# A change to a kernel

A Trainium2 kernel in Tile for eight cores. Each change is traced through the code before it is run; then its result is given, and at the end why.

## The inputs

From the reference program:

~~~python
D_MODEL = 2048
BATCH = 1
SEQ = 512
DEPTH = 1
CONV_WIDTH = D_MODEL // 2
CONV_KERNEL = 31
ATTN_WIDTH = D_MODEL - CONV_WIDTH
N_HEADS = 16
HEAD_DIM = ATTN_WIDTH // N_HEADS
MIX_WIDTH = CONV_WIDTH + ATTN_WIDTH
DILATED_PATTERNS = ((128, 1), (512, 4), (2048, 16))
SPLITS = (CONV_WIDTH, CONV_WIDTH, CONV_WIDTH, ATTN_WIDTH, ATTN_WIDTH, ATTN_WIDTH, ATTN_WIDTH)
IN_WIDTH = sum(SPLITS)
SPLIT_POINTS = tuple(int(i) for i in np.cumsum(SPLITS)[:-1])
RMS_EPS = 1e-6
LN_EPS = 1e-5
MASK_VALUE = -1e30
kernel_name = "hybrid_conformer_conv_dilated_attn"
_drawn_inputs = setup_float32
def setup_float32(seed: int = 0) -> dict:
    key = jax.random.key(0)
    ks = jax.random.split(key, 13)
    f32 = jnp.float32
    nrm = lambda k, shape, scale: jax.random.normal(k, shape, f32) * scale
    return {
        "x": nrm(ks[0], (BATCH, SEQ, D_MODEL), 1.0),
        "norm_g": 1.0 + nrm(ks[1], (DEPTH, D_MODEL), 0.02),
        "w_in": nrm(ks[2], (DEPTH, D_MODEL, IN_WIDTH), D_MODEL ** -0.5),
        "conv_w": nrm(ks[3], (DEPTH, CONV_KERNEL, CONV_WIDTH), CONV_KERNEL ** -0.5),
        "conv_b": nrm(ks[4], (DEPTH, CONV_WIDTH), 0.01),
        "conv_norm_g": 1.0 + nrm(ks[5], (DEPTH, CONV_WIDTH), 0.02),
        "conv_norm_b": nrm(ks[6], (DEPTH, CONV_WIDTH), 0.01),
        "conv_pw_w": nrm(ks[7], (DEPTH, CONV_WIDTH, CONV_WIDTH), CONV_WIDTH ** -0.5),
        "conv_pw_b": nrm(ks[8], (DEPTH, CONV_WIDTH), 0.01),
        "q_norm_g": 1.0 + nrm(ks[9], (DEPTH, HEAD_DIM), 0.02),
        "k_norm_g": 1.0 + nrm(ks[10], (DEPTH, HEAD_DIM), 0.02),
        "w_out": nrm(ks[11], (DEPTH, MIX_WIDTH, D_MODEL), MIX_WIDTH ** -0.5),
    }
def setup_float32(seed=0):
    import zlib
    import numpy as np
    out = dict(_drawn_inputs(seed))
    spreads = {}
    factors = {'norm_g': 6.809,
     'conv_b': 36.335,
     'conv_norm_g': 33.959,
     'conv_norm_b': 64.0,
     'conv_pw_b': 52.396,
     'q_norm_g': 8.0,
     'k_norm_g': 8.0}
    for name, (base, spread) in spreads.items():
        noise = np.random.default_rng([zlib.crc32(name.encode()), seed]).standard_normal(out[name].shape)
        drawn = base * np.exp(spread * noise) if base else spread * noise
        out[name] = jnp.asarray(drawn.astype(out[name].dtype))
    for name, factor in factors.items():
        out[name] = (out[name] * factor).astype(out[name].dtype)
    return out
def setup_inputs():
    return {k: jnp.asarray(v).astype(jnp.bfloat16) for k, v in setup_float32(0).items()}
~~~

## The kernel

This version passes the check below.

~~~python
import ml_dtypes
import numpy as np
from concourse import mybir
import concourse.bass as bass
from concourse.kernels.custom_comms.operand import get_peer_info
from concourse.libnrt import PhysicalAddress, logical_to_physical_core_id
BF = mybir.dt.bfloat16
F32 = mybir.dt.float32
ACT = mybir.ActivationFunctionType
ALU = mybir.AluOpType
GROUPS = [list(range(8))]
ORDER = (
    "val1:P: glu1:P: zv:D: bg10:P: zg:D: tg:A: bg11:P: up:D: ag10:P: us32:D: us12:A: us21:D: us23:D: us01:A: us13:D: "
    "ag11:P: us30:D: us33:D: us20:A: us31:D: us00:D: us02:A: us10:D: q00:P:4 q03:P: us03:D: us22:D: us11:D: zsb:D: "
    "conv:P:5 zsa:D: ttb:A: tta:A: sga:D: q01:P: cv:D: bc_sga:P: q02:P: sgb:D: bc_c:P: q20:P:6 q23:P: sq0:A: red0:D: "
    "q21:P: m20:D: rp0:P: mu:P:7 q22:P: dd:D: q30:P:0 q33:P: zk0:D: dsq:A: zn0:D: sq2:A: T0:P:1 var:P:2 qkT0:A: "
    "q10:P:3 q13:P: ve:D: red2:D: lr:P: m22:D: q11:P: rp2:P: lrb:D: lrp:P:5 S0:P:74 q12:P: l1:D: q31:P: mx00:D: "
    "sq1:A: l2:P: mx01:D: zk2:A: q32:P: red1:D: ex00:A: v00:P:1 m21:D: zn2:D: ex01:A: v01:P: rp1:P: rl00:D: sq3:A: "
    "dl00:D: rl01:D: T2:P:2 dl01:D: P00:P:5 vt0:A: v10:P:7 red3:D: zk1:A: l3:D: P01:P:4 v20:P:6 qkT2:A: m23:D: "
    "zn1:D: tl:A: v21:P: pt00:A: T1:P:1 pt01:A: v11:P: un:D: qkT1:A: O0:P:2 S1:P:35 vt1:D: S2:P:41 yb0:D: pw0:P:7 "
    "mx11:D: bc_yb0:P: rp3:P: mx20:D: ex11:A: pw1:P: mx21:D: ex20:A: pw2:P:2 rl11:D: mx10:D: pw3:P: ex21:A: y10:D: "
    "v30:P:5 ya0:D: ex10:A: y11:D: bc_ya0:P: v31:P: ya1:D: pob0:P:4 zn3:D: vt3:A: bc_ya1:P: zk3:D: dl11:D: rl20:D: "
    "rl10:D: T3:P:1 dl10:D: P11:P:3 dl20:D: qkT3:A: P10:P:7 rl21:D: P20:P:2 dl21:D: pt11:A: S3:P:50 pt10:A: "
    "poa00:P:4 pt20:A: mx31:D: poa30:P:1 mx30:D: ex31:A: P21:P:3 O1:P:7 poa01:P:4 ex30:A: rl31:D: poa11:P:2 dl31:D: "
    "fin0:D: pt21:A: P31:P:0 yb1:D: bc_o0:P: rl30:D: poa10:P:2 bc_yb1:P: dl30:D: pt31:A: vt2:D: P30:P:5 O2:P:4 "
    "pt30:A: poa20:P:3 yb2:D: bc_yb2:P: O3:P:7 pob1:P:2 yb3:D: bc_yb3:P: poa21:P:3 fin1:D: pob2:P:3 bc_o1:P: "
    "poa31:P:1 fin2:D: pob3:P:1 bc_o2:P: fin3:D: bc_o3:P:"
).split()
def input_shard_spec():
    all8 = ("core_a", "core_b", "hbm")
    return {
        "x": (None, None, all8),
        "norm_g": (None, all8),
        "conv_w": (None, None, all8),
        "conv_b": (None, all8),
        "w_out": (None, None, all8),
    }
def _mask_table():
    i = np.arange(128)[:, None]
    xx = np.arange(512)[None, :]
    d = i + 384 - xx
    c = ((d >= 0) & (d <= 128)).astype(np.float64)
    c += (d >= 0) & (d % 4 == 0)
    c += (d >= 0) & (d % 16 == 0)
    return np.where(c > 0, -np.log(np.maximum(c, 1.0)), 1e30).astype(np.float32)
def kernel(tc, ins, outs):
    nc = tc.nc
    x = ins["x"][0]
    w_in = ins["w_in"][0].rearrange("(r k p) (s c) -> p k r s c", k=2, p=128, s=7)
    out = outs[0][0]
    mask_d = nc.inline_tensor(_mask_table(), name="mask_tab")
    with tc.sbuf_pool(name="sb", bufs=1) as sb, tc.psum_pool(name="ps", bufs=1) as ps:
        def T(shape, dt, name):
            return sb.tile(shape, dt, name=name)
        def PK(shape, name, bank):
            return ps.tile(shape, F32, name=name, tag=f"k{bank}")
        def after(inst, dep):
            tc.add_manual_dep(inst.ins, dep.ins.name,
                              mybir.DependencyInfo(mybir.DependencyClass.Sync, mybir.DependencyReason.DATA))
            return inst
        h_all = [[T([128, 8, 256], BF, f"h_all{kt}{th}") for th in range(2)] for kt in range(2)]
        ss_all = T([128, 8, 4], F32, "ss_all")
        c_all = T([128, 8, 64], BF, "c_all")
        sga_all = T([128, 8, 64], BF, "sga_all")
        yb_all = [T([128, 8, 128], BF, f"yb_all{b}") for b in range(4)]
        ya_all = [T([128, 4, 8, 64], BF, f"ya_all{i}") for i in range(2)]
        o_all = [h_all[0][0], h_all[0][1], h_all[1][0], h_all[1][1]]
        shared = [t[:] for t in (*h_all[0], *h_all[1], ss_all, c_all, sga_all, *yb_all, *ya_all)]
        x_t = T([128, 4, 256], BF, "x_t")
        ident = T([128, 128], BF, "ident")
        identf_t = T([128, 160], F32, "identf_t")
        stage_g = T([2, 128], BF, "stage_g")
        stage_c = T([32, 128], BF, "stage_c")
        stage = T([32, 128], BF, "stage")
        g2 = T([128, 2, 64], BF, "g2")
        w_val, w_glu, w_bg, w_ag = (T([128, 2, 8, 128], BF, f"w_{n}") for n in ("val", "glu", "bg", "ag"))
        w_qkv = T([128, 2, 8, 384], BF, "w_qkv")
        w_pw = T([128, 8, 1024], BF, "w_pw")
        w_o = T([128, 16, 256], BF, "w_o")
        mask = T([128, 512], F32, "mask")
        warm = T([128, 512], BF, "warm")
        nc.vector.memset(ident[:], 0.0)
        nc.vector.memset(warm[:], 0.0)
        neghalf = T([128, 8], F32, "neghalf")
        nc.vector.memset(neghalf[:], -0.5)
        with tc.collective(replica_groups=GROUPS, shared_outs=shared, sems=20) as cc, tc.manual_schedule():
            sem_i = [0]
            done, done_o = cc.sems[18:20]
            bc_inc = nc.gpsimd.remote_dma_broadcast_local_sem_inc
            held = []
            def bcast(dst, src, **kw):
                s = cc.sems[sem_i[0]]
                sem_i[0] += 1
                inc = cc.remote_dma_broadcast_einops(dst, src, remote_sem=s, local_sem=done, **kw)
                if held:
                    cc.wait_inc(done, bc_inc, acquire_for_writing=[held.pop()])
                held.append(src)
                cc.wait_inc(s, inc, acquire=[dst])
            pid = nc.sync.partition_id()
            for hf in range(2):
                nc.scalar.dma_start(out=x_t[:, 2 * hf:2 * hf + 2, :],
                                    in_=x[hf * 256:(hf + 1) * 256, :].rearrange("(t p) c -> p t c", p=128))
            nc.scalar.dma_start(out=stage_g[:], in_=ins["norm_g"][0].rearrange("(r c) -> r c", c=128))
            nc.gpsimd.affine_select(out=ident[:], in_=ident[:], compare_op=ALU.not_equal, fill=1.0, base=0,
                                    pattern=[[-1, 128]], channel_multiplier=1)
            act_first = T([128, 8], F32, "act_first")
            nc.scalar.activation(act_first[:], neghalf[:], ACT.Tanh)
            nc.vector.memset(stage_c[:], 0.0)
            onesk = T([128, 128], BF, "onesk")
            nc.vector.memset(onesk[:], 1.0 / 1024.0)
            up = T([128, 546], BF, "up")
            nc.vector.memset(up[:, 0:32], 0.0)
            nc.vector.memset(up[:, 544:546], 0.0)
            def load_w(dst, s, kt, dep=None, r0=0, r1=8):
                i = nc.sync.dma_start(out=dst, in_=w_in[:, kt, r0:r1, s, bass.ds(pid * 128, 128)])
                if dep is not None:
                    after(i, dep)
                return i
            load_w(w_val[:, 0], 0, 0)
            load_w(w_glu[:, 0, 0:4], 1, 0, None, 0, 4)
            identf = identf_t[:, 0:128]
            rep32 = identf_t[:, 128:160]
            nc.vector.tensor_copy(identf, ident[:])
            nc.vector.tensor_reduce(rep32, ident[:].rearrange("p (s m) -> p m s", s=4), mybir.AxisListType.X, ALU.add)
            def warmup(n):
                wp = PK([128, 512], "wp", 0)
                for i in range(n):
                    nc.tensor.matmul(wp[:], warm[:, 0:128], warm[:], start=True, stop=True)
            warmup(5)
            gps = PK([128, 2], "gps", 3)
            gv = T([128, 2], F32, "gv")
            hps = {}
            hs = {}
            def transp(kt, th):
                hp = hps[kt, th] = PK([128, 256], f"hp{kt}{th}", (4, 5, 6, 7)[2 * kt + th])
                for j in range(2):
                    nc.tensor.matmul(hp[:, j * 128:(j + 1) * 128], x_t[:, 2 * th + j, kt * 128:(kt + 1) * 128], ident[:],
                                     start=True, stop=True)
            def h_evict(kt, th, eng):
                h_ = hs[kt, th] = T([128, 256], BF, f"hs{kt}{th}")
                if eng == "v":
                    i = nc.vector.tensor_scalar(h_[:], hps[kt, th][:], gv[:, kt:kt + 1], None, ALU.mult)
                else:
                    i = nc.scalar.activation(h_[:], hps[kt, th][:], ACT.Identity, scale=gv[:, kt:kt + 1])
                return i
            def h_send(kt, th):
                bcast(h_all[kt][th][:], hs[kt, th][:], repeat="R p t -> S p R t")
                return cc.last_trigger
            transp(0, 0)
            nc.tensor.matmul(gps[:], stage_g[:], ident[0:2, 0:2], start=True, stop=True)
            nc.vector.tensor_copy(gv[:], gps[:])
            transp(0, 1)
            h_evict(0, 0, "v")
            h_send(0, 0)
            e01 = h_evict(0, 1, "s")
            h_send(0, 1)
            load_w(w_glu[:, 0, 4:8], 1, 0, e01, 4, 8)
            for r0 in (0, 4):
                load_w(w_bg[:, 0, r0:r0 + 4], 6, 0, None, r0, r0 + 4)
            load_w(w_ag[:, 0], 2, 0)
            load_w(w_val[:, 1], 0, 1)
            nc.sync.dma_start(out=stage_c[0:31, :], in_=ins["conv_w"][0])
            row = 0
            rows = {}
            for nm, n in (("conv_norm_g", 8), ("conv_norm_b", 8), ("conv_pw_b", 8), ("conv_b", 1)):
                nc.sync.dma_start(out=stage[row:row + n, :], in_=ins[nm][0].rearrange("(r c) -> r c", c=128))
                rows[nm] = (row, row + n)
                row += n
            nrow = row
            transp(1, 0)
            transp(1, 1)
            ssp = T([128, 4], F32, "ssp")
            junk = T([128, 256], F32, "junk")
            for t in range(4):
                nc.scalar.activation(junk[:], x_t[:, t, :], ACT.Square, accum_out=ssp[:, t:t + 1])
            bcast(ss_all[:], ssp[:], repeat="R p t -> S p R t")
            warmup(7)
            def proj(z, w, kt, ths=(0, 1), rs=range(8)):
                i = None
                for th in ths:
                    for r in rs:
                        i = nc.tensor.matmul(z[:, th * 256:(th + 1) * 256], w[:, kt, r, :], h_all[kt][th][:, r, :],
                                             start=(kt == 0 and th == 0 and r == 0), stop=(kt == 1 and r == 7),
                                             skip_group_check=True)
                return i
            z_val = PK([128, 512], "z_val", 0)
            z_glu = PK([128, 512], "z_glu", 1)
            z_bg = PK([128, 512], "z_bg", 2)
            z_ag = PK([128, 512], "z_ag", 3)
            m0 = proj(z_val, w_val, 0, (0,), range(1))
            for r in range(1, 8):
                nc.tensor.matmul(z_val[:, 0:256], w_val[:, 0, r, :], h_all[0][0][:, r, :], start=False, stop=False,
                                 skip_group_check=True)
            after(h_evict(1, 0, "v"), m0)
            h_send(1, 0)
            e11 = h_evict(1, 1, "v")
            h_send(1, 1)
            load_w(w_glu[:, 1, 0:4], 1, 1, e11, 0, 4)
            load_w(w_glu[:, 1, 4:8], 1, 1, None, 4, 8)
            load_w(w_bg[:, 1], 6, 1)
            load_w(w_ag[:, 1], 2, 1)
            for kt in range(2):
                for r0 in (0, 4):
                    for sec in range(2):
                        load_w(w_qkv[:, kt, r0:r0 + 4, sec * 128:(sec + 1) * 128], 3 + sec, kt, None, r0, r0 + 4)
            for j, nm in enumerate(("q_norm_g", "k_norm_g")):
                nc.sync.dma_start(out=g2[:, j, :], in_=ins[nm][0:1, :].broadcast_to([128, 64]))
            for kt in range(2):
                load_w(w_qkv[:, kt, :, 256:384], 5, kt)
            proj(z_glu, w_glu, 0, (0,), range(4))
            proj(z_val, w_val, 0, (1,))
            proj(z_glu, w_glu, 0, (1,), range(4))
            proj(z_glu, w_glu, 0, (0, 1), range(4, 8))
            msx = T([128, 4], F32, "msx")
            nc.vector.tensor_reduce(msx[:], ss_all[:].rearrange("p r t -> p t r"), mybir.AxisListType.X, ALU.add)
            nc.vector.tensor_scalar(msx[:], msx[:], 1.0 / 2048.0, 1e-6, ALU.mult, ALU.add)
            rstd = T([128, 4], F32, "rstd")
            nc.gpsimd.tensor_tensor(rstd[:], msx[:], neghalf[:, 0:4], ALU.pow)
            epsx = T([128, 4], F32, "epsx")
            nc.vector.tensor_scalar(epsx[:], msx[:], 1e-6, None, ALU.mult)
            for rs in (range(4), range(4, 8)):
                proj(z_bg, w_bg, 0, rs=rs)
            vecs = T([128, 32], F32, "vecs")
            def V(nm):
                a, b = rows[nm]
                return vecs[:, a:b]
            cw = T([128, 32], F32, "cw")
            proj(z_ag, w_ag, 0)
            rb_hi, rb_lo = T([128, 4], BF, "rb_hi"), T([128, 4], BF, "rb_lo")
            nc.vector.tensor_copy(rb_hi[:], rstd[:])
            nc.vector.tensor_tensor(rb_lo[:], rstd[:], rb_hi[:], ALU.subtract)
            rb4 = T([128, 2, 4, 128], BF, "rb4")
            for i, r_ in enumerate((rb_hi, rb_lo)):
                nc.vector.tensor_copy(rb4[:, i], r_[:].unsqueeze(2).broadcast_to([128, 4, 128]))
            rps = PK([128, 512], "rps", 5)
            for b in range(4):
                for i in range(2):
                    nc.tensor.matmul(rps[:, b * 128:(b + 1) * 128], rb4[:, i, b, :], ident[:], start=(i == 0), stop=(i == 1))
            rbc = T([128, 512], F32, "rbc")
            nc.scalar.activation(rbc[:], rps[:], ACT.Copy)
            dw = T([128, 32, 32], BF, "dw")
            gqk = T([128, 64], F32, "gqk")
            def small():
                vecs_ps = PK([128, 32], "vecs_ps", 6)
                nc.tensor.matmul(vecs_ps[:, 0:nrow], stage[0:nrow, :], ident[0:nrow, 0:nrow], start=True, stop=True)
                cwp = PK([128, 4, 8], "cwp", 7)
                for s in range(4):
                    for g in range(4):
                        nc.tensor.matmul(cwp[32 * s:32 * s + 32, g, :], stage_c[:, 32 * g:32 * g + 32], ident[0:32, 8 * s:8 * s + 8],
                                         start=True, stop=True)
                nc.vector.tensor_copy(vecs[:, 0:nrow], vecs_ps[:, 0:nrow])
                nc.vector.tensor_copy(cw[:], cwp[:].rearrange("p g j -> p (g j)"))
                nc.vector.tensor_tensor(dw[:], cw[:].unsqueeze(2).broadcast_to([128, 32, 32]),
                                        rep32.unsqueeze(1).broadcast_to([128, 32, 32]), ALU.mult)
            fl = lambda t: t[:].rearrange("p s t -> p (s t)")
            bc = lambda nm: V(nm).unsqueeze(2).broadcast_to([128, 8, 64])
            t_ = {}
            act = nc.scalar.activation
            dve = nc.vector
            def copy(eng, dst, src):
                if eng == "A":
                    return act(dst, src, ACT.Copy)
                return dve.tensor_copy(dst, src)
            def SB(name, shape, dt=F32):
                t_[name] = T(shape, dt, name)
                return t_[name][:]
            def PT(name, shape, bank):
                t_[name] = PK(shape, name, bank)
                return t_[name][:]
            up_ = up
            us = T([128, 4, 520], BF, "us")
            vt = T([128, 4, 128], BF, "vt")
            qkT = T([128, 2, 512], BF, "qkT")
            yb = T([128, 512], BF, "yb")
            ya = T([128, 8, 64], BF, "ya")
            y1 = T([128, 8, 64], F32, "y1")
            sga = T([128, 8, 64], BF, "sga")
            oss = [T([128, 256], BF, f"os{t}") for t in range(4)]
            wpv = ins["conv_pw_w"][0].rearrange("(t p) c -> p t c", p=128)
            wov = ins["w_out"][0].rearrange("(t p) c -> p t c", p=128)
            def gate_zs(z, nm):
                dve.tensor_tensor(SB(f"zs{nm}", [128, 512]), z[:], rbc[:], ALU.mult)
            def gate_tt(nm):
                act(SB(f"tt{nm}", [128, 512]), t_[f"zs{nm}"][:], ACT.Tanh, scale=0.5)
            def st_qkv(b, part, banks):
                if part == 0:
                    PT(f"zq{b}", [128, 256], banks[0])
                kt = int(part in (1, 2))
                for r in (range(4) if part < 2 else range(4, 8)):
                    nc.tensor.matmul(t_[f"zq{b}"][:], h_all[kt][b // 2][:, r, (b % 2) * 128:(b % 2) * 128 + 128],
                                     w_qkv[:, kt, r, 0:256], start=(kt == 0 and r == 0), stop=(kt == 1 and r == 7))
            def st_v(b, kt, banks):
                if kt == 0:
                    PT(f"zw{b}", [128, 128], banks[0])
                for r in range(8):
                    nc.tensor.matmul(t_[f"zw{b}"][:], h_all[kt][b // 2][:, r, (b % 2) * 128:(b % 2) * 128 + 128],
                                     w_qkv[:, kt, r, 256:384], start=(kt == 0 and r == 0), stop=(kt == 1 and r == 7))
            def st_us(s_, g, eng):
                copy(eng, us[32 * s_:32 * s_ + 32, g, :], up[32 * g:32 * g + 32, 2 + 8 * s_:522 + 8 * s_])
            def st_conv(bank):
                cps = PT("cps", [128, 512], bank)
                for j in range(8):
                    for g in range(4):
                        nc.tensor.matmul(cps[32 * g:32 * g + 32, :], dw[:, g * 8 + j, :], us[:, g, j:j + 512],
                                         start=(j == 0), stop=(j == 7))
            def st_cv():
                cv = SB("cv", [128, 8, 64], BF)
                i = dve.tensor_scalar(cv.rearrange("p s t -> p (s t)"), t_["cps"][:], 0.5, V("conv_b"), ALU.mult, ALU.add)
                after(nc.sync.dma_start(out=mask[:], in_=mask_d[:, :]), i)
                for q in range(4):
                    nc.sync.dma_start(out=w_pw[:, 2 * q:2 * q + 2, :], in_=wpv[:, 2 * q:2 * q + 2, :])
                nc.sync.dma_start(out=w_o[:, 8:16, :], in_=wov[:, 8:16, :])
                nc.sync.dma_start(out=w_o[:, 0:8, :], in_=wov[:, 0:8, :])
            def st_mu(bank):
                mu = PT("mu", [128, 64], bank)
                for r in range(8):
                    nc.tensor.matmul(mu, onesk[:], c_all[:, r, :], start=(r == 0), stop=(r == 7))
            def st_var(bank):
                var = PT("var", [64, 1], bank)
                for r in range(8):
                    nc.tensor.matmul(var, t_["dsq"][:, r, :], onesk[:, 0:1], start=(r == 0), stop=(r == 7))
            def st_pw(i, banks):
                if i % 2 == 0:
                    PT(f"pwp{i // 2}", [128, 4, 64], banks[0])
                for m in (2 * i, 2 * i + 1):
                    for k in range(8):
                        nc.tensor.matmul(t_[f"pwp{i // 2}"][:, m % 4, :], w_pw[:, k, m * 128:(m + 1) * 128], t_["un"][:, k, :],
                                         start=(k == 0), stop=(k == 7))
            hslice = lambda t, h: t[:, 4 * h:4 * h + 4, :].rearrange("p s t -> p (s t)")
            def st_y1(h):
                dve.scalar_tensor_tensor(y1[:, 4 * h:4 * h + 4, :], t_[f"pwp{h}"][:], 0.5,
                                         V("conv_pw_b")[:, 4 * h:4 * h + 4].unsqueeze(2).broadcast_to([128, 4, 64]),
                                         ALU.mult, ALU.add)
            def st_zn(b):
                z, rp = t_[f"zq{b}"], t_[f"rp{b}"]
                if "gqk" not in t_:
                    t_["gqk"] = gqk
                    dve.scalar_tensor_tensor(gqk[:], g2[:, 0, :], -0.125, g2[:, 1, :], ALU.mult, ALU.mult)
                if f"n{b}" not in t_:
                    SB(f"n{b}", [128, 256], BF)
                for hd in range(2):
                    sl = slice(hd * 64, (hd + 1) * 64)
                    dve.scalar_tensor_tensor(t_[f"n{b}"][:, sl], z[:, sl], rp[:, hd:hd + 1], gqk[:], ALU.mult, ALU.mult)
            def st_zk(b, eng):
                z, rp = t_[f"zq{b}"], t_[f"rp{b}"]
                if f"n{b}" not in t_:
                    SB(f"n{b}", [128, 256], BF)
                n_ = t_[f"n{b}"]
                if eng == "A":
                    for hd in range(2):
                        sl = slice(128 + hd * 64, 128 + (hd + 1) * 64)
                        act(n_[:, sl], z[:, sl], ACT.Identity, scale=rp[:, 2 + hd:3 + hd])
                else:
                    dve.tensor_tensor(n_[:, 128:256].rearrange("p (h d) -> p h d", h=2),
                                      z[:, 128:256].rearrange("p (h d) -> p h d", h=2),
                                      rp[:, 2:4].unsqueeze(2).broadcast_to([128, 2, 64]), ALU.mult)
            def st_T(b, bank):
                tp = PT(f"tp{b}", [128, 2, 128], bank)
                for j in range(2):
                    nc.tensor.matmul(tp[:, j, :], t_[f"n{b}"][:, j * 128:(j + 1) * 128], ident[:], start=True, stop=True)
            def st_S(b, banks):
                for hd in range(2):
                    hs_ = slice(hd * 64, hd * 64 + 64)
                    sp = PT(f"sp{b}{hd}", [128, (b + 1) * 128], banks[hd])
                    nc.tensor.matmul(sp, qkT[hs_, 0, b * 128:(b + 1) * 128], qkT[hs_, 1, 0:(b + 1) * 128], start=True, stop=True)
            def st_mx(b, hd):
                sm = SB(f"sm{b}{hd}", [128, (b + 1) * 128])
                dve.tensor_tensor_reduce(sm, t_[f"sp{b}{hd}"][:], mask[:, (3 - b) * 128:512], 1.0, 3e38, ALU.add, ALU.min,
                                         SB(f"mx{b}{hd}", [128, 1]))
            def st_ex(b, hd):
                act(SB(f"pe{b}{hd}", [128, (b + 1) * 128], BF), t_[f"sm{b}{hd}"][:], ACT.Exp, scale=-1.0,
                    bias=t_[f"mx{b}{hd}"][:], accum_out=SB(f"ls{b}{hd}", [128, 1]))
            def st_P(b, hd, bank):
                pp = PT(f"pp{b}{hd}", [128, (b + 1) * 128], bank)
                for j in range(b + 1):
                    sl = slice(j * 128, (j + 1) * 128)
                    nc.tensor.matmul(pp[:, sl], t_[f"pe{b}{hd}"][:, sl], t_[f"dl{b}{hd}"][:], start=True, stop=True)
            def st_O(b, bank):
                op = PT(f"op{b}", [128, 128], bank)
                for hd in range(2):
                    hs_ = slice(hd * 64, hd * 64 + 64)
                    for j in range(b + 1):
                        nc.tensor.matmul(op[hs_, :], vt[:, j, hs_], t_[f"pt{b}{hd}"][:, j * 128:(j + 1) * 128],
                                         start=(j == 0), stop=(j == b))
            po_n = [0] * 4
            def po_mm(t, lw, banks):
                if po_n[t] == 0:
                    PT(f"po{t}", [128, 256], banks[0])
                for l, w in lw:
                    po_n[t] += 1
                    nc.tensor.matmul(t_[f"po{t}"][:], l, w, start=(po_n[t] == 1), stop=(po_n[t] == 16))
            sent = [0]
            def send(t):
                sem = cc.sems[sem_i[0]]
                sem_i[0] += 1
                sent[0] += 1
                for arm in tc.SwitchCoreId([mybir.EngineType.Pool]):
                    rank = arm.logical % 8
                    pa_of = lambda r: PhysicalAddress.from_phys(
                        logical_to_physical_core_id(arm.logical - rank + r, arm.node_id_4), node_id=arm.node_id_4)
                    root = pa_of(0)
                    mask_of = lambda pa: get_peer_info(pa, root).peer_dma_mask
                    count = lambda pa: bin(mask_of(pa)).count("1")
                    if rank == 0:
                        cc.wait_inc(sem, sum(count(pa_of(r)) for r in range(1, 8)), acquire=[o_all[t][:]])
                    else:
                        cc.remote_dma(o_all[t][:, rank, :], oss[t][:], remote_sem=sem, local_sem=done_o, pid=root.pnc,
                                      routing_id=root.rid, dma_engine_mask=mask_of(arm.pa))
                        if sent[0] == 4:
                            cc.wait_inc(done_o, 4 * count(arm.pa), acquire_for_writing=[o[:] for o in oss],
                                        block_collective=True)
                if sent[0] == 4:
                    cc.wait_inc(done, bc_inc, acquire_for_writing=held, block_collective=True)
                with tc.If(pid == 0):
                    rows = out[t * 128:(t + 1) * 128, :]
                    nc.sync.dma_start(out=rows[:, 0:256], in_=oss[t][:])
                    nc.sync.dma_start(out=rows[:, 256:2048], in_=o_all[t][:, 1:8, :].rearrange("p r c -> p (r c)"))
            def bcq(nm):
                if nm[0] == "o":
                    return send(int(nm[1]))
                if nm == "c":
                    bcast(c_all[:], t_["cv"][:], rearrange="R p S t -> S p R t")
                elif nm == "sga":
                    bcast(sga_all[:], sga[:], rearrange="R p S t -> S p R t")
                elif nm[:2] == "ya":
                    h = int(nm[2])
                    bcast(ya_all[h][:], ya[:, 4 * h:4 * h + 4, :], repeat="R p m t -> S p m R t")
                else:
                    b = int(nm[2])
                    bcast(yb_all[b][:], yb[:, b * 128:(b + 1) * 128], repeat="R p t -> S p R t")
            n_of = lambda b: (b + 1) * 128
            SINGLE = dict(
                val1=lambda: proj(z_val, w_val, 1),
                glu1=lambda: [small()] + [proj(z_glu, w_glu, 1, rs=rs) for rs in (range(4), range(4, 8))],
                zv=lambda: dve.tensor_tensor(SB("zv", [128, 512]), z_val[:], rbc[:], ALU.mult),
                zg=lambda: dve.tensor_tensor(SB("zg", [128, 512]), z_glu[:], rbc[:], ALU.mult),
                tg=lambda: act(SB("tg", [128, 512]), t_["zg"][:], ACT.Tanh, scale=0.5),
                up=lambda: dve.scalar_tensor_tensor(up[:, 32:544], t_["tg"][:], 1.0, t_["zv"][:], ALU.add, ALU.mult),
                cv=st_cv,
                zsb=lambda: gate_zs(z_bg, "b"),
                zsa=lambda: gate_zs(z_ag, "a"),
                ttb=lambda: gate_tt("b"),
                tta=lambda: gate_tt("a"),
                sgb=lambda: dve.scalar_tensor_tensor(SB("sgb", [128, 512]), t_["ttb"][:], 1.0, t_["zsb"][:], ALU.add, ALU.mult),
                sga=lambda: dve.scalar_tensor_tensor(fl(sga), t_["tta"][:], 1.0, t_["zsa"][:], ALU.add, ALU.mult),
                dd=lambda: dve.tensor_tensor(SB("dd", [128, 8, 64]), c_all[:],
                                             t_["mu"][:].unsqueeze(1).broadcast_to([128, 8, 64]), ALU.subtract),
                dsq=lambda: act(SB("dsq", [128, 8, 64], BF), t_["dd"][:], ACT.Square),
                ve=lambda: dve.tensor_scalar(SB("ve", [64, 1]), t_["var"][:], 1e-5, None, ALU.add),
                lr=lambda: nc.gpsimd.tensor_tensor(SB("lr", [64, 1]), t_["ve"][:], neghalf[0:64, 0:1], ALU.pow),
                lrb=lambda: dve.tensor_copy(SB("lrb", [64, 128]), t_["lr"][:].broadcast_to([64, 128])),
                l1=lambda: dve.tensor_tensor(SB("l1", [128, 8, 64]), t_["dd"][:],
                                             t_["lrp"][:].unsqueeze(1).broadcast_to([128, 8, 64]), ALU.mult),
                tl=lambda: act(SB("tl", [128, 8, 64]), t_["l3"][:], ACT.Tanh, scale=0.5),
                un=lambda: dve.scalar_tensor_tensor(SB("un", [128, 8, 64], BF).rearrange("p s t -> p (s t)"), fl(t_["tl"]), 1.0,
                                                    fl(t_["l3"]), ALU.add, ALU.mult),
            )
            def issue(nm, eng, banks):
                f, d = nm.rstrip("0123456789"), [int(c) for c in nm[len(nm.rstrip("0123456789")):]]
                ve = dve if eng == "D" else nc.gpsimd
                if nm.startswith("bc_"):
                    bcq(nm[3:])
                elif nm in SINGLE:
                    SINGLE[nm]()
                elif nm[:3] in ("bg1", "ag1"):
                    proj(*((z_bg, w_bg) if f == "bg" else (z_ag, w_ag)), 1, (d[1],))
                elif nm in ("l2", "l3"):
                    src, g = (t_["l1"], "conv_norm_g") if nm == "l2" else (t_["l2"], "conv_norm_b")
                    ve.tensor_tensor(SB(nm, [128, 8, 64]), src[:], bc(g), ALU.mult if nm == "l2" else ALU.add)
                elif nm[:2] == "y1":
                    st_y1(int(nm[2]))
                elif f == "ya":
                    dve.scalar_tensor_tensor(hslice(ya, d[0]), hslice(y1, d[0]), 0.5, hslice(sga_all, d[0]), ALU.mult, ALU.mult)
                elif f == "q":
                    st_qkv(d[0], d[1], banks)
                elif f == "v":
                    st_v(d[0], d[1], banks)
                elif f == "us":
                    st_us(d[0], d[1], eng)
                elif f == "conv":
                    st_conv(banks[0])
                elif f == "mu":
                    st_mu(banks[0])
                elif f == "var":
                    st_var(banks[0])
                elif f == "lrp":
                    nc.tensor.matmul(PT("lrp", [128, 64], banks[0]), t_["lrb"][:], identf[0:64, 0:64], start=True, stop=True)
                elif f == "pw":
                    st_pw(d[0], banks)
                elif f == "sq":
                    act(SB(f"sqb{d[0]}", [128, 256]), t_[f"zq{d[0]}"][:, 0:256], ACT.Square)
                elif f == "vt":
                    if eng == "A":
                        act(vt[:, d[0], :], t_[f"zw{d[0]}"][:], ACT.Identity, scale=rstd[:, d[0]:d[0] + 1])
                    else:
                        dve.tensor_scalar(vt[:, d[0], :], t_[f"zw{d[0]}"][:], rstd[:, d[0]:d[0] + 1], None, ALU.mult)
                elif f == "red":
                    dve.tensor_reduce(SB(f"msr{d[0]}", [128, 4]), t_[f"sqb{d[0]}"][:].rearrange("p (h d) -> p h d", h=4),
                                      mybir.AxisListType.X, ALU.add)
                elif nm[:2] == "m2":
                    b = int(nm[2])
                    dve.tensor_scalar(SB(f"msb{b}", [128, 4]), t_[f"msr{b}"][:], 1.0 / 64.0, epsx[:, b:b + 1], ALU.mult, ALU.add)
                elif f == "rp":
                    nc.gpsimd.tensor_tensor(SB(nm, [128, 4]), t_[f"msb{d[0]}"][:], neghalf[:, 0:4], ALU.pow)
                elif f == "zn":
                    st_zn(d[0])
                elif f == "zk":
                    st_zk(d[0], eng)
                elif f == "T":
                    st_T(d[0], banks[0])
                elif f == "qkT":
                    copy(eng, qkT[:, :, d[0] * 128:(d[0] + 1) * 128], t_[f"tp{d[0]}"][:])
                elif f == "S":
                    st_S(d[0], banks)
                elif f == "mx":
                    st_mx(*d)
                elif f == "ex":
                    st_ex(*d)
                elif f == "rl":
                    dve.reciprocal(SB(nm, [128, 1]), t_[f"ls{d[0]}{d[1]}"][:])
                elif f == "dl":
                    dve.tensor_scalar(SB(nm, [128, 128], BF), ident[:], t_[f"rl{d[0]}{d[1]}"][:], None, ALU.mult)
                elif f == "P":
                    st_P(*d, banks[0])
                elif f == "pt":
                    copy(eng, SB(nm, [128, n_of(d[0])], BF), t_[f"pp{d[0]}{d[1]}"][:])
                elif f == "O":
                    st_O(d[0], banks[0])
                elif f == "yb":
                    sl = slice(d[0] * 128, (d[0] + 1) * 128)
                    dve.scalar_tensor_tensor(yb[:, sl], t_[f"op{d[0]}"][:], 0.5, t_["sgb"][:, sl], ALU.mult, ALU.mult)
                elif f == "pob":
                    po_mm(d[0], [(yb_all[d[0]][:, r, :], w_o[:, 8 + r, :]) for r in range(8)], banks)
                elif f == "poa":
                    po_mm(d[0], [(ya_all[d[1]][:, m, 2 * d[0]:2 * d[0] + 2, :], w_o[:, 4 * d[1] + m, :]) for m in range(4)], banks)
                elif f == "fin":
                    dve.tensor_tensor(oss[d[0]][:], t_[f"po{d[0]}"][:], x_t[:, d[0], :], ALU.add)
                else:
                    raise ValueError(nm)
            for item in ORDER:
                nm, eng, bk = item.split(":")
                issue(nm, eng, [int(c) for c in bk])
~~~

## The check

Each version is built for the chip and then run in the instruction-level simulator with its race detector on. The run must end, and the outputs must be finite and agree with the reference within bounds. A version can fail by a data race, a semaphore race, a deadlock, NaN or inf, wrong values, a read of memory that it has not written, or a refusal by the build. The simulator fills memory that was never written with NaN and refuses most reads of bytes that still belong to an earlier tile. Tile gives a tile its slot at its first write; tiles of one tag take their slots in the order in which the code first writes them, while other ready work may be reordered; a deadlock over slots is found when the kernel is built.

## Change 1, to the kernel above

~~~diff
--- before.py
+++ after.py
@@ -10,21 +10,21 @@
 ALU = mybir.AluOpType
 GROUPS = [list(range(8))]
 ORDER = (
-    "val1:P: glu1:P: zv:D: bg10:P: zg:D: tg:A: bg11:P: up:D: ag10:P: us32:D: us12:A: us21:D: us23:D: us01:A: us13:D: "
-    "ag11:P: us30:D: us33:D: us20:A: us31:D: us00:D: us02:A: us10:D: q00:P:4 q03:P: us03:D: us22:D: us11:D: zsb:D: "
-    "conv:P:5 zsa:D: ttb:A: tta:A: sga:D: q01:P: cv:D: bc_sga:P: q02:P: sgb:D: bc_c:P: q20:P:6 q23:P: sq0:A: red0:D: "
-    "q21:P: m20:D: rp0:P: mu:P:7 q22:P: dd:D: q30:P:0 q33:P: zk0:D: dsq:A: zn0:D: sq2:A: T0:P:1 var:P:2 qkT0:A: "
-    "q10:P:3 q13:P: ve:D: red2:D: lr:P: m22:D: q11:P: rp2:P: lrb:D: lrp:P:5 S0:P:74 q12:P: l1:D: q31:P: mx00:D: "
-    "sq1:A: l2:P: mx01:D: zk2:A: q32:P: red1:D: ex00:A: v00:P:1 m21:D: zn2:D: ex01:A: v01:P: rp1:P: rl00:D: sq3:A: "
-    "dl00:D: rl01:D: T2:P:2 dl01:D: P00:P:5 vt0:A: v10:P:7 red3:D: zk1:A: l3:D: P01:P:4 v20:P:6 qkT2:A: m23:D: "
-    "zn1:D: tl:A: v21:P: pt00:A: T1:P:1 pt01:A: v11:P: un:D: qkT1:A: O0:P:2 S1:P:35 vt1:D: S2:P:41 yb0:D: pw0:P:7 "
-    "mx11:D: bc_yb0:P: rp3:P: mx20:D: ex11:A: pw1:P: mx21:D: ex20:A: pw2:P:2 rl11:D: mx10:D: pw3:P: ex21:A: y10:D: "
-    "v30:P:5 ya0:D: ex10:A: y11:D: bc_ya0:P: v31:P: ya1:D: pob0:P:4 zn3:D: vt3:A: bc_ya1:P: zk3:D: dl11:D: rl20:D: "
-    "rl10:D: T3:P:1 dl10:D: P11:P:3 dl20:D: qkT3:A: P10:P:7 rl21:D: P20:P:2 dl21:D: pt11:A: S3:P:50 pt10:A: "
-    "poa00:P:4 pt20:A: mx31:D: poa30:P:1 mx30:D: ex31:A: P21:P:3 O1:P:7 poa01:P:4 ex30:A: rl31:D: poa11:P:2 dl31:D: "
-    "fin0:D: pt21:A: P31:P:0 yb1:D: bc_o0:P: rl30:D: poa10:P:2 bc_yb1:P: dl30:D: pt31:A: vt2:D: P30:P:5 O2:P:4 "
-    "pt30:A: poa20:P:3 yb2:D: bc_yb2:P: O3:P:7 pob1:P:2 yb3:D: bc_yb3:P: poa21:P:3 fin1:D: pob2:P:3 bc_o1:P: "
-    "poa31:P:1 fin2:D: pob3:P:1 bc_o2:P: fin3:D: bc_o3:P:"
+    "val1:P: glu1:P: zv:D: bg10:P: zg:D: tg:A: bg11:P: up:D: ag10:P: us02:D: us01:A: us11:D: us21:D: us23:A: us33:D: "
+    "ag11:P: us12:D: us03:D: us30:A: us10:D: us00:D: us31:A: us22:D: q00:P:4 q03:P: us20:D: us13:D: us32:D: zsa:D: "
+    "conv:P:5 tta:A: sga:D: q01:P: cv:D: q02:P: zsb:D: bc_c:P: q20:P:6 q23:P: bc_sga:P: ttb:A: q21:P: sq0:A: sgb:D: "
+    "q22:P: red0:D: mu:P:7 sq2:A: m20:D: q30:P:0 q33:P: dd:D: rp0:P: red2:D: dsq:A: q31:P: m22:D: zk0:D: q32:P: "
+    "rp2:P: zn0:D: var:P:1 sq3:A: T0:P:3 v00:P:5 ve:D: zn2:D: qkT0:A: lr:P: v01:P: zk2:D: lrb:D: S0:P:27 T2:P:4 "
+    "vt0:A: lrp:P:1 mx01:D: qkT2:A: q10:P:3 q13:P: mx00:D: ex01:A: l1:D: ex00:A: rl01:D: red3:D: l2:P: q11:P: m23:D: "
+    "rl00:D: q12:P: dl00:D: dl01:D: P00:P:6 P01:P:5 rp3:P: v30:P:7 sq1:A: l3:D: pt00:A: pt01:A: v31:P: red1:D: tl:A: "
+    "O0:P:4 m21:D: v10:P:2 vt3:A: rp1:P: un:D: v11:P: zn3:D: pw0:P:1 vt1:A: zn1:D: zk3:A: pw1:P: zk1:D: yb0:D: "
+    "T1:P:6 bc_yb0:P: pw2:P:5 y10:D: qkT1:A: T3:P:7 ya0:D: S1:P:23 S2:P:04 qkT3:D: bc_ya0:P: mx10:D: S3:P:16 mx11:D: "
+    "pw3:P: ex10:A: mx31:D: ex11:A: pob0:P:7 rl10:D: ex31:A: rl11:D: dl10:D: dl11:D: P10:P:2 mx21:D: P11:P:3 pt10:A: "
+    "poa20:P:6 mx30:D: pt11:A: ex21:A: poa10:P:4 mx20:D: O1:P:2 rl31:D: ex30:A: poa00:P:7 dl31:D: yb1:D: y11:D: "
+    "P31:P:3 ex20:A: bc_yb1:P: v20:P:1 ya1:D: pt31:A: rl30:D: bc_ya1:P: v21:P: dl30:D: rl21:D: dl21:D: P30:P:0 "
+    "rl20:D: dl20:D: P21:P:2 vt2:D: pt30:A: P20:P:5 pob1:P:4 pt21:A: pt20:A: O3:P:3 O2:P:1 yb3:D: poa01:P:7 yb2:D: "
+    "bc_yb3:P: poa11:P:4 bc_yb2:P: fin0:D: poa31:P:0 bc_o0:P: fin1:D: poa30:P:0 bc_o1:P: pob3:P:0 poa21:P:6 fin3:D: "
+    "pob2:P:6 bc_o3:P: fin2:D: bc_o2:P:"
 ).split()
 def input_shard_spec():
     all8 = ("core_a", "core_b", "hbm")
@@ -64,8 +64,8 @@
         sga_all = T([128, 8, 64], BF, "sga_all")
         yb_all = [T([128, 8, 128], BF, f"yb_all{b}") for b in range(4)]
         ya_all = [T([128, 4, 8, 64], BF, f"ya_all{i}") for i in range(2)]
-        o_all = [h_all[0][0], h_all[0][1], h_all[1][0], h_all[1][1]]
-        shared = [t[:] for t in (*h_all[0], *h_all[1], ss_all, c_all, sga_all, *yb_all, *ya_all)]
+        o_all = [T([128, 8, 256], BF, f"o_all{t}") for t in range(4)]
+        shared = [t[:] for t in (*h_all[0], *h_all[1], ss_all, c_all, sga_all, *yb_all, *ya_all, *o_all)]
         x_t = T([128, 4, 256], BF, "x_t")
         ident = T([128, 128], BF, "ident")
         identf_t = T([128, 160], F32, "identf_t")
~~~

### Trace

1. The diff in order.
   - Hunk 1 replaces `ORDER`: per-engine issue order, engine letters, and the banks (tags `k0`..`k7`, one slot each).
   - Hunk 2 makes `o_all` four new tiles `[128, 8, 256]` bf16 instead of the four `h_all` tiles, and appends them to `shared`.
   - Semaphore code, shapes and stage functions are unchanged.

2. Is every stage still present once, with its pieces? The sixteen `us` copies are 02 01 11 21 23 33 | 12 03 30 10 00 31 22 | 20 13 32, a full 4x4 set before `conv`. Each `zq{b}` gets parts 0, 3, 1, 2, so `start` falls on kt=0 r=0 and `stop` on kt=1 r=7. Each `v` runs kt 0 then 1. `po_n` reaches 16 before each `fin`: po0 = pob0 8 + poa00 4 + poa01 4; po1 = poa10, pob1, poa11; po2 = poa20, poa21, pob2; po3 = poa31, poa30, pob3. Nothing is missing.

3. Does any stage read a name before it is made? Early part: `zsa`, `tta`, `sga` precede `bc_sga`; `cv` precedes `bc_c`; `zsb`, `ttb`, `sgb` follow each other. `mu` follows `bc_c`; then `dd`, `dsq`, `var`, `ve`, `lr`, `lrb`, `lrp`, `l1`, `l2`, `l3`, `tl`, `un`, `pw0` appear in that order. For block 0: `sq0`, `red0`, `m20`, `rp0`, `zk0`, `zn0`, `T0`, `qkT0`, `S0`. Block 1: `sq1`, `red1`, `m21`, `rp1`, `zn1`, `zk1`, `T1`, `qkT1`, `S1`. Blocks 2 and 3 have the same chain. The first `zn` is `zn0`, which also makes `gqk`. Closed.

4. The attention tail has longer inputs. `S2` reads `qkT` columns 0..383: `qkT0`, `qkT2`, `qkT1` all precede it. `S3` follows `qkT3:D`. `O1` needs `vt0`, `vt1`, `pt10`, `pt11`, all earlier. `O3` reads `vt[:, 0..3]`: `vt2:D` stands before `pt30`, and `O3` after `pt20`. `O2` follows `pt21` and `pt20`. `yb3` and `yb2` follow their `O`; `bc_yb3` and `bc_yb2` follow both. `pob3` and `pob2` come after their broadcasts. `ya0` follows `y10` and `bc_sga`; `ya1` follows `y11`, itself after `pw3`. `poa20`, `poa10`, `poa00` follow `bc_ya0`, while `poa01`, `poa11`, `poa31`, `poa21` follow `bc_ya1`. Each read has its writer ahead.

5. Can one bank's new tile be written on PE while an old reader sits later in the order, making a slot cycle? Traced bank by bank, with the last reader in brackets.
   - k0: z_val [zv], zq3 [sq3, zn3, zk3], sp20 [mx20], pp30 [pt30], po3.
   - k1: z_glu [zg], var [ve], lrp [l1], pwp0 [y10], sp30 [mx30], zw2 [vt2], op2.
   - k2: z_bg [zsb], sp00 [mx00], zw1 [vt1], sp10 [mx10], pp10 [pt10], op1 [yb1], pp21.
   - k3: z_ag [zsa], tp0 [qkT0], zq1 [sq1, zn1, zk1], sp11 [mx11], pp11 [pt11], pp31 [pt31], op3.

6. The other four banks.
   - k4: zq0 [sq0, zk0, zn0], tp2 [qkT2], op0 [yb0], sp21 [mx21], po1.
   - k5: rps [rbc], cps [cv], zw0 [vt0], pp01 [pt01], pwp1 [y11], pp20.
   - k6: vecs_ps, zq2 [sq2, zn2, zk2], pp00 [pt00], tp1 [qkT1], sp31 [mx31], po2.
   - k7: cwp, mu [dd], sp01 [mx01], zw3 [vt3], tp3 [qkT3], po0.

   In each case the bracketed readers stand in `ORDER` before the next tile's first matmul: `T2:P:4` after `zn0`, `S2:P:04` after `zk3` and `yb0`, `P20:P:5` after `y11`, `v20:P:1` after `mx30`. Since every dependency points backwards in one common list, in-order engines cannot form a cycle.

7. Could two matmuls of different row tiles meet in one bank? `S` uses rows 0..63 and 64..127, and the Trainium skill (PSUM) says two row tiles must not write one bank at once. The pairs 27, 23, 04 and 16 are each two distinct banks. `st_O` splits columns with full rows, which that page allows. No accumulation group shares a bank with another open one: the interleaved `zq`, `po` and `pwp` chains each own a bank, and inside `pwp` each m group finishes its eight k before the next starts.

8. Are the moved operations legal for their engines? `qkT3:D` is a vector copy with one PSUM input; `zk0`, `zk1` and `zk2` on D take one PSUM tensor and an SBUF `rp`. `zk3:A` and `vt1:A` use a scale column. Pool receives only `lr`, `l2` and `rp*`, all SBUF, so the rule that GpSimd cannot touch PSUM holds.

9. Broadcast bookkeeping: h 4, ss 1, c, sga, yb 4, ya 2, o 4 make 17 uses, below the 18 entries before `done`. Swapping `bc_c` ahead of `bc_sga` changes only which source `held` carries; the order is the same on all cores. A source slice is not rewritten after its send: `ya1` writes `ya[:, 4:8]` while `ya0` may still be read, and `yb` slices are disjoint. Ahead of the fourth send, `held` contains the `yb2` source, and the last `wait_inc(done, ...)` clears it.

10. Is a Pool or cross-core wait now circular? Pool order includes `rp3` before `rp1` before `bc_yb0`; all inputs of each come earlier in the list. `bc_ya0` waits on every core's `ya0`, which needs `bc_sga` only. `bc_o0`, `bc_o1`, `bc_o3`, `bc_o2` follow fin0, fin1, fin3, fin2. `sent[0] == 4` is reached at `bc_o2`, when all four `oss` have been sent. No cycle.

11. The new `o_all`: who writes it before core 0 reads? Ranks 1..7 write `o_all[t][:, rank, :]`; core 0 runs `cc.wait_inc(sem, sum(...), acquire=[o_all[t][:]])` and then reads only `[:, 1:8, :]`. Index 0 is never written, yet that quarter-KiB slice comes from `oss[t]` instead. Both sets of tiles are in `shared`, like `c_all`. Removing the alias with `h_all` also removes the hazard of a remote write over projection input, so early sends harm nothing.

12. Space: 4 x 8 x 256 x 2 = 16,384 bytes per partition are added. Large tiles as declared: shared about 34.9 KB, weights and mask about 55 KB, remaining fixed buffers about 31 KB, staged `SB` tiles about 59 KB, together near 180,000; with the addition about 196,400 plus a little padding. The usable space is about 208 KiB, leaving some 15 KB. It fits.

13. Weighing: the riskiest new access is core 0's read of the fresh `o_all` tiles, closed by `acquire=[o_all[t][:]]` with the slice `1:8`. The next is bank recycling, which the reader lists of steps 5 and 6 close. No fault was found; the forecast is a pass, with remaining doubt over how the collective treats the new shared tiles.

Verdict before the run: it passes the check (chance of passing: 90 in 100).

### Result

The version passed the check.

## Why change 1 passed

A near version failed with a data race:

~~~text
concourse.bass_interp.WorkerRaceCondition: Worker process crashed during simulation: 1 (exit code 1)
Worker 1 raised bass_rust.RaceCondition: Multi-core race on h_all01_101: prior op issued by core 0, current op issued by core 6 (detected on core 0)
WRITE(h_all01_101) without proper synchronization with prior op READ(h_all01_101) which is core 0 PE instruction #914, but this WRITE is only synchronized with core 0 PE instructions through #885.
Prior Instruction I-4277 :  PE Ldweights in=[dt.bfloat16@h_all01_101_set+1536:[[2048, 128], [1, 128]]] tile_size=(128, 128) tile_position=(0, 0)  layer=timed_kernel
[cut]
~~~

From that version to this one:

~~~diff
--- before.py
+++ after.py
@@ -65,6 +65,6 @@
         yb_all = [T([128, 8, 128], BF, f"yb_all{b}") for b in range(4)]
         ya_all = [T([128, 4, 8, 64], BF, f"ya_all{i}") for i in range(2)]
-        o_all = [h_all[0][0], h_all[0][1], h_all[1][0], h_all[1][1]]
-        shared = [t[:] for t in (*h_all[0], *h_all[1], ss_all, c_all, sga_all, *yb_all, *ya_all)]
+        o_all = [T([128, 8, 256], BF, f"o_all{t}") for t in range(4)]
+        shared = [t[:] for t in (*h_all[0], *h_all[1], ss_all, c_all, sga_all, *yb_all, *ya_all, *o_all)]
         x_t = T([128, 4, 256], BF, "x_t")
         ident = T([128, 128], BF, "ident")
~~~

The place that could break is the landing of the peers' output slices on core 0. A push is a remote write, and `cc.wait_inc(sem, ..., acquire=[o_all[t][:]])` orders only core 0's own later accesses; it does not hold the sender. With the old `o_all = [h_all[0][0], h_all[0][1], ...]`, `send(1)` on core 6 writes `h_all[0][1]` on core 0.

Of what core 6 needs from core 0 before that send, the last pieces are `yb0`, `ya0`, `yb1` and `ya1`; the last PE work behind these is `O1`. The new `ORDER` puts `poa00`, `P31` and then `v20` after `O1`, and `v20` reads `h_all[0][1]`. Nothing orders that read before core 6's write.

The near version's message says so: the WRITE to `h_all01_101` is synchronized only through PE #885, the read is #914. Counting a weight load and a matmul each, 8 for `poa00`, 8 for `P31`, then 13 up to and including the r=6 load in `v20`, gives 29, exactly the gap; likely the pair is `v20` and core 6's slice 6.

In the first kernel `v20` and `v30` stand before `O1`, so core 0's `yb1` covered them. Now `o_all` has its own tiles, which core 0 touches only after the acquire. The rule comes from the tools' settled facts and the message.

On a chip. No chip run of this version is shown, and a pass in the simulator leaves that open.

The trace in hindsight. The forecast was right. Step 11 decided it: it saw that separate tiles end the remote write over projection input, but never traced `v20` against `O1`; step 13 ranks core 0's read as riskiest instead.

False: step 7, "No accumulation group shares a bank": `st_conv` holds four groups open in bank 5, on different quadrants. Step 9, "changes only which source": the `cc.sems` slots of c and sga swap too. Step 10, "bc_ya0 waits on every core's ya0, which needs bc_sga only": the push waits for no peer, and `ya0` also needs `y10`, hence `bc_c`. Step 11, "quarter-KiB slice": 256 bf16 are 512 bytes.

For the check, the pass settles the doubt about the new shared tiles. No step rested on left-out lines.

To carry over. When a reordering moves a PE read of a buffer that peers later overwrite by a push, check that something the sender must receive from the reading core depends on that read or on later PE work of that core, and does not merely stand after it in the list; otherwise the push can race with the read, and moving the read back or giving the landing buffer its own memory cures it.
